# A change to a kernel

A Trainium2 kernel in Tile. Each change is traced through the code before it is run; then its result is given, and at the end why.

## The inputs

From the reference program:

~~~python
D_MODEL = 1024
BATCH = 1
SEQ = 256
DEPTH = 1
CONV_DIM = D_MODEL
CONV_WIDTH = 31
GMLP_DIM = D_MODEL
GMLP_HEADS = 8
GMLP_HEAD_DIM = GMLP_DIM // GMLP_HEADS
CHUNK = 128
N_EXPERTS = 32
TOP_K = 4
D_EXPERT = D_MODEL
SWIGLU_ALPHA = 1.702
SWIGLU_LIMIT = 7.0
MOE_BLOCK = 256
LN_EPS = 1e-5
DEEPNORM_ALPHA = (2.0 * DEPTH) ** 0.25
DEEPNORM_BETA = (8.0 * DEPTH) ** -0.25
N_MOD = 6
IN_WIDTHS = (CONV_DIM, CONV_DIM, GMLP_DIM, GMLP_DIM, D_MODEL, D_MODEL)
IN_DIM = sum(IN_WIDTHS)
IN_SPLITS = tuple(int(s) for s in np.cumsum(IN_WIDTHS)[:-1])
kernel_name = "conformer_gmlp_moe_deepnorm_block"
_first_inputs = setup_inputs
_narrow_inputs = setup_inputs
~~~

The reference program's inputs, by name, type and shape:

~~~text
x: float32 [1, 256, 1024]
c: float32 [1, 1024]
w_ada: float32 [1, 1024, 6144]
b_ada: float32 [1, 6144]
w_in: float32 [1, 1024, 6144]
b_in: float32 [1, 6144]
conv_w: float32 [1, 31, 1024]
conv_b: float32 [1, 1024]
ln_a_g: float32 [1, 1024]
ln_a_b: float32 [1, 1024]
w_pa: float32 [1, 1024, 1024]
b_pa: float32 [1, 1024]
ln_v_g: float32 [1, 1024]
ln_v_b: float32 [1, 1024]
w_s: float32 [1, 8, 128, 128]
b_s: float32 [1, 8, 128]
w_pb: float32 [1, 1024, 1024]
b_pb: float32 [1, 1024]
w_out: float32 [1, 1024, 1024]
b_out: float32 [1, 1024]
post1_g: float32 [1, 1024]
post1_b: float32 [1, 1024]
w_router: float32 [1, 1024, 32]
b_router: float32 [1, 32]
w_up: float32 [1, 32, 1024, 2048]
b_up: float32 [1, 32, 2048]
w_down: float32 [1, 32, 1024, 1024]
b_down: float32 [1, 32, 1024]
post2_g: float32 [1, 1024]
post2_b: float32 [1, 1024]
~~~

## The kernel

This version passes the check below. Parts that the changes do not touch are left out, as marked.

~~~python
from contextlib import ExitStack
import concourse.bass as bass
import concourse.tile as tile
from concourse import mybir
from concourse._compat import with_exitstack
F32 = mybir.dt.float32
F32R = mybir.dt.float32r
BF16 = mybir.dt.bfloat16
I32 = mybir.dt.int32
U32 = mybir.dt.uint32
AF = mybir.ActivationFunctionType
ALU = mybir.AluOpType
AX = mybir.AxisListType
ET = mybir.EngineType
PSUM = bass.MemoryType.PSUM
P = 128
D = 1024
T = 256
KC = D // P
NE = 32
TAPS = 31
EPS = 1e-5
ALPHA = 2.0 ** 0.25
LIMIT = 7.0
SWISH = 1.702
UNITS = 20
NRAW = 4
A0 = 2
WO_WORK = 5
POOL_TILES = (0, 2, 4, 6)
TAPS_PER_STEP = (3, 3, 2, 2, 3, 5, 5, 4)
DBG = None
@with_exitstack
def tile_decoder_block(ctx: ExitStack, tc: tile.TileContext,
                       x, c, w_ada, b_ada, w_in, b_in, conv_w, conv_b, ln_a_g, ln_a_b, w_pa, b_pa,
                       ln_v_g, ln_v_b, w_s, b_s, w_pb, b_pb, w_out, b_out, post1_g, post1_b,
                       w_router, b_router, w_up, b_up, w_down, b_down, post2_g, post2_b, out):
    nc = tc.nc
    V, S, G, PE = nc.vector, nc.scalar, nc.gpsimd, nc.tensor
    cst = ctx.enter_context(tc.tile_pool(name="cst", bufs=1))
    wp = ctx.enter_context(tc.tile_pool(name="wp", bufs=UNITS))
    psz = ctx.enter_context(tc.tile_pool(name="psz", bufs=4, space=PSUM))
    pst = ctx.enter_context(tc.tile_pool(name="pst", bufs=2, space=PSUM))
    psy = ctx.enter_context(tc.tile_pool(name="psy", bufs=2, space=PSUM))
    p1 = tc.tile_pool(name="p1", bufs=1)
    pp1 = p1.__enter__()
    ctx.enter_context(tc.manual_schedule(engines={ET.PE, ET.SP}))
    in_order = tc.manual_schedule(engines={ET.Activation, ET.DVE, ET.Pool})
    in_order.__enter__()
    def dbg(name, ap):
        if DBG is not None:
            DBG(nc, name, ap)
    def unit(name, dtype=F32):
        return wp.tile([P, 2048], dtype, tag="w", name=name)
    def unit_kt(name, dtype=F32):
        return unit(name, dtype).rearrange("p (k t) -> p k t", k=KC)
    def unit_jd(name, dtype=F32):
        return unit(name, dtype).rearrange("p (j d) -> p j d", j=2)
    def kt(t):
        return t.rearrange("p (k t) -> p k t", k=KC)
    def jd(t):
        return t.rearrange("p (j d) -> p j d", j=2)
    def hilo(name):
        return [unit_kt(name + "h", F32R), unit_kt(name + "l", F32R)]
    def ztile(name):
        return psz.tile([P, 512], F32, tag="z", name=name)
    def ttile(name):
        return pst.tile([P, 512], F32, tag="t", name=name)
    def ytile(name):
        return psy.tile([P, 512], F32, tag="y", name=name)
    xt = unit_jd("xt")
    U_a, U_b = unit("U_a"), unit("U_b")
    U_c, U_d, U_e, U_f = unit("U_c"), unit("U_d"), unit("U_e"), unit("U_f")
    acc = unit_kt("acc")
    raws = [unit_kt(f"raw{i}") for i in range(NRAW)]
    hls = [hilo(f"hl{i}") for i in range(2)]
    hT = cT = hilo("hT")
    gT = mT = hilo("gT")
    xn, sgA, h2 = jd(U_a), kt(U_a), jd(U_a)
    sgB, h2T = kt(U_b), kt(U_b)
    vt, uT = jd(U_c), kt(U_d)
    scale2, shift2 = U_c[:, :D], U_d[:, :D]
    wT, bs = [U_e[:, i * D:(i + 1) * D].rearrange("p (h t) -> p h t", h=8) for i in range(2)]
    gate2, bdn = U_e[:, :D], U_e[:NE, D:]
    sg, sq = kt(U_f), kt(U_f)
    plan = [(w_ada, h * T) for h in range(8)]
    taken = [0, 0]
    start_raws = (raws + [acc] + [kt(u) for u in (U_b, U_c, U_d, U_e)])[:8]
    def raw_of(i):
        return start_raws[i] if i < 8 else raws[i % NRAW]
    released = set()
    def fetch():
        while taken[1] < len(plan):
            i = taken[1]
            last = i - NRAW if i >= 8 + NRAW else i % NRAW if i > 7 else None
            if last is not None and last not in released:
                return
            w, col0 = plan[i]
            nc.sync.dma_start(raw_of(i), w[0].rearrange("(k p) n -> p k n", p=P)[:, :, col0:col0 + T])
            taken[1] += 1
    def take(w, col0):
        i = taken[0]
        assert i < taken[1] and plan[i][1] == col0 and plan[i][0].tensor.name == w.tensor.name, (i, col0)
        taken[0] += 1
        return i
    def release(i):
        released.add(i)
        fetch()
    rows = pp1.tile([P, 4, P], F32, name="rows")
    V.memset(rows, 0.0)
    def row_load(dst0, src, i=0):
        n = src.shape[-1] // P
        nc.sync.dma_start(rows[dst0:dst0 + n, i, :], src.rearrange("o (r q) -> (o r) q", q=P))
    crow = pp1.tile([KC, P], F32, name="crow")
    nc.sync.dma_start(crow, c.rearrange("o (r q) -> (o r) q", q=P))
    nc.sync.dma_start(xt, x[0].rearrange("(j p) d -> p j d", p=P))
    row_load(0, b_ada, 3)
    row_load(0, b_in)
# ... lines 119 to 126 left out
    def bcast_row(src, name):
        t = pp1.tile([P, D], F32, tag="bc", name=name, bufs=3)
        nc.sync.dma_start(t, src.to_broadcast([P, D]))
        return t
    zp = pp1.tile([P, KC * (T + TAPS - 1)], F32, name="zp")
# ... lines 132 to 135 left out
    gate1 = pp1.tile([P, D], F32, name="gate1")
    ident = cst.tile([P, P], F32, name="ident")
    G.memset(ident, 0.0)
    G.affine_select(out=ident, in_=ident, compare_op=ALU.not_equal, fill=1.0, base=0,
                    pattern=[[-1, P]], channel_multiplier=1)
    ones = cst.tile([P, P], F32, name="ones")
    V.memset(ones, 1.0)
    esel = cst.tile([P, NE], F32, name="esel")
    V.tensor_reduce(esel, ident.rearrange("p (g e) -> p e g", e=NE), axis=AX.X, op=ALU.add)
    gsel = esel[:, 0:1]
    iota = cst.tile([P, P], F32, name="iota")
    G.iota(iota, pattern=[[1, P]], base=0, channel_multiplier=0, allow_small_or_imprecise_dtypes=True)
    iotap = cst.tile([P, 1], F32, name="iotap")
    G.iota(iotap, pattern=[[0, 1]], base=0, channel_multiplier=1, allow_small_or_imprecise_dtypes=True)
    iotaq = cst.tile([P, 4], F32, name="iotaq")
    G.iota(iotaq, pattern=[[-1, 4]], base=0, channel_multiplier=1, allow_small_or_imprecise_dtypes=True)
    fg, bg, pg, late = [], [], [], []
    def run_late():
        while late:
            late.pop(0)()
    def work(n, p=0):
        for i in range(n):
            for q in (fg, bg, fg, pg):
                if q:
                    q.pop(0)()
        for _ in range(min(4 if p < 48 else 0, len(fg))):
            fg.pop(0)()
    def rsqrt_ops(y, v, t):
        yi = y.bitcast(I32)
        ops = [lambda: V.tensor_scalar(v, v, 0.5, 0.5 * EPS, op0=ALU.mult, op1=ALU.add),
               lambda: V.tensor_scalar(yi, v.bitcast(I32), -0.5, 0x5EF759DF - 2 ** 31, op0=ALU.mult, op1=ALU.add)]
        for _ in range(3):
            if v.shape[-1] == 1:
                ops += [lambda: V.scalar_tensor_tensor(t, y, v, y, op0=ALU.mult, op1=ALU.mult)]
            else:
                ops += [lambda: V.tensor_tensor(t, y, y, ALU.mult), lambda: V.tensor_tensor(t, t, v, ALU.mult)]
            ops += [lambda: V.scalar_tensor_tensor(y, t, 1.5, y, op0=ALU.subtract, op1=ALU.mult)]
        return ops
    def ln_ops(src, name):
        st = cst.tile([P, 2, 6], F32, tag="lnst", name=name + "st", bufs=2)
        mv = cst.tile([P, 4], F32, tag="lnmv", name=name + "mv", bufs=4)
        ops = [lambda q=q: V.bn_stats(st[:, q, :], src[:, q * 512:(q + 1) * 512]) for q in range(2)]
        ops += [lambda: V.bn_aggr(mv[:, 0:2], st)]
        return ops + rsqrt_ops(mv[:, 2:3], mv[:, 1:2], mv[:, 3:4]), mv[:, 0:1], mv[:, 2:3]
    def affine_parts(dst, src, g, b, name):
        ops, mu, rs = ln_ops(src, name)
        hs = [slice(q * 512, (q + 1) * 512) for q in range(2)]
        return ops[:3], ops[3:], [
            lambda q=q: V.scalar_tensor_tensor(dst[:, q], src[:, q], mu, g[:, q], op0=ALU.subtract, op1=ALU.mult)
            for q in hs], [
            lambda q=q: V.scalar_tensor_tensor(dst[:, q], dst[:, q], rs, b[:, q], op0=ALU.mult, op1=ALU.add) for q in hs]
    def weave(a, b):
        out = []
        for i in range(max(len(a), len(b))):
            out += a[i:i + 1] + b[i:i + 1]
        return out
    def affine_ops(dst, src, g, b, name):
        stats, chain, first, second = affine_parts(dst, src, g, b, name)
        return stats + weave(chain, [lambda: None] + first) + second
    def run(ops):
        for f in ops:
            f()
    def flush():
        run(fg)
        fg.clear()
    def both(a, b):
        for f, g in zip(a, b):
            f()
            g()
    def transpose(dst, src):
        PE.transpose(dst, src, ident[:src.shape[0], :src.shape[0]])
    def split_into(dst, k, full):
        S.activation(dst[0][:, k, :], full, AF.Copy)
        late.append(lambda: V.tensor_tensor(dst[1][:, k, :], full, dst[0][:, k, :], ALU.subtract))
    pr = cst.tile([P, 4, P], F32, name="pr")
    cond = cst.tile([P, KC], F32, name="cond")
    modc = cst.tile([P, 16], F32, name="modc")
    def mod_rows(h):
        unit_no = take(w_ada, h * T)
        w = raw_of(unit_no)
        ps = ytile(f"psmod{h}")
        for kk in range(2):
            for g in range(4):
                k = g * 2 + kk
                PE.matmul(ps[g * 32:(g + 1) * 32, :T], cond[:, k:k + 1].to_broadcast([P, 32]),
                          w[:, k, :], start=kk == 0, stop=kk == 1)
        release(unit_no)
        r = pp1.tile([P, T], F32, tag="modr", name=f"modr{h}", bufs=3)
        return r, lambda: S.activation(r, ps[:, :T], AF.Copy)
    def mod_col(h, r):
        tp = ttile(f"tpmod{h}")
        for q in range(2):
            PE.matmul(tp[:, q:q + 1], r[:, q * P:(q + 1) * P], gsel, start=True, stop=True)
        V.scalar_tensor_tensor(modc[:, h * 2:(h + 1) * 2], tp[:, 0:2], 1.0 if h >= 4 else 0.0,
                               pr[:, 3, h * 2:(h + 1) * 2], op0=ALU.add, op1=ALU.add)
    parts = []
    done = {}
    nsplit = [0, None]
    def need(w, col0, n=1):
        ids = []
        for i in range(n):
            ids.append(len(parts))
            parts.append((w, col0 + i * P))
        return ids
    def split_upto(n):
        while nsplit[0] <= min(n, len(parts) - 1):
# ... lines 242 to 244 left out
            if i % 2 == 0:
                nsplit[1] = take(w, col0)
            cs = slice(i % 2 * P, (i % 2 + 1) * P)
            hl = hl_of(i)
            raw = raw_of(nsplit[1])
            S.activation(hl[0][:, :, cs], raw[:, :, cs], AF.Copy)
            def low(i=i, raw=raw, cs=cs, hl=hl, no=nsplit[1]):
                V.tensor_tensor(hl[1][:, :, cs], raw[:, :, cs], hl[0][:, :, cs], ALU.subtract)
                if i % 2:
                    release(no)
            late.append(low)
    special = {}
    def hl_of(i):
        return special.get(i // 2) or hls[i // 2 % 2]
    def mm3(ps, a, b):
        for k in range(KC):
            PE.matmul(ps, a[0][k], b[0][k], start=k == 0, stop=False)
            PE.matmul(ps, a[0][k], b[1][k], start=False, stop=False)
        for k in range(KC):
            PE.matmul(ps, a[1][k], b[0][k], start=False, stop=k == KC - 1)
    def ksl(a, lo, hi):
        return [a[:, k, lo:hi] for k in range(KC)]
    steps = []
    def dense_cm(w, col0, actT, emit, name):
        def mm(ch, part):
            ps = ztile(f"{name}p{ch}")
            c0 = part % 2 * P
            mm3(ps[:, :T], [ksl(a, c0, c0 + P) for a in hl_of(part)], [ksl(a, 0, T) for a in actT])
            return lambda: emit(ch, ps[:, :T])
        return [(ids[0], lambda ch=ch, p=ids[0]: mm(ch, p))
                for ch, ids in ((ch, need(w, col0 + ch * P)) for ch in range(8))]
    def dense_tm(w, col0, actT, emit, name):
        def mm(u, j, part):
            ps = ztile(f"{name}p{u}{j}")
            mm3(ps[:, :T], [ksl(a, j * P, (j + 1) * P) for a in actT], [ksl(a, 0, T) for a in hl_of(part)])
            return lambda: emit(j, u, ps[:, :T])
        out = []
        for u in range(4):
            ids = need(w, col0 + u * T, 2)
            out += [(ids[1], lambda u=u, j=j, p=ids[0]: mm(u, j, p)) for j in range(2)]
        return out
    def run_steps(steps):
        after = None
        for i, (p, f) in enumerate(steps):
# ... lines 289 to 296 left out
            if p is not None:
                work(TAPS_PER_STEP[p // 8] if p < 50 else 2 if p < 56 else 1 if p < 64 else WO_WORK, p)
                run_late()
        if after:
            after()
        run_late()
    def conv_tap(w, k):
        i = w * KC + k
        return pr[:, 1 + i // 124, i % 124:i % 124 + 1]
    def tap(k, w):
        if w == 0:
            V.tensor_scalar(acc[:, k, :], zpv[:, k, 0:T], conv_tap(0, k), pr[:, 0, 48 + k:49 + k],
                            op0=ALU.mult, op1=ALU.add)
        else:
            V.scalar_tensor_tensor(acc[:, k, :], zpv[:, k, w:w + T], conv_tap(w, k), acc[:, k, :],
                                   op0=ALU.mult, op1=ALU.add)
    def pool_tap(k, w):
        if w == 0:
            S.activation(acc[:, k, :], zpv[:, k, 0:T], AF.Identity, scale=conv_tap(0, k), bias=pr[:, 0, 48 + k:49 + k])
        else:
            t = pp1.tile([P, T], F32, tag="ptap", name=f"pt{k}_{w}", bufs=3)
            S.activation(t, zpv[:, k, w:w + T], AF.Copy, scale=conv_tap(w, k))
            G.tensor_tensor(acc[:, k, :], acc[:, k, :], t, ALU.add)
    def emit_gate(ch, ps):
        S.activation(sg[:, ch, :], ps, AF.Sigmoid, bias=pr[:, 0, 8 + ch:9 + ch])
    def emit_val(ch, ps):
        V.scalar_tensor_tensor(zpv[:, ch, TAPS - 1:], ps, pr[:, 0, ch:ch + 1], sg[:, ch, :],
                               op0=ALU.add, op1=ALU.mult)
        for w in range(TAPS):
            if ch in POOL_TILES:
                pg.append(lambda k=ch, w=w: pool_tap(k, w))
            else:
                bg.append(lambda k=ch, w=w: tap(k, w))
    def emit_v(j, u, ps):
        V.tensor_tensor(vt[:, j, u * T:(u + 1) * T], ps, row_bc["bv"][:, u * T:(u + 1) * T], ALU.add)
        late.append(lambda: S.activation(vt[:, j, u * T:(u + 1) * T], vt[:, j, u * T:(u + 1) * T], AF.Gelu))
    def emit_u(ch, ps):
        S.activation(uT[:, ch, :], ps, AF.Gelu, bias=pr[:, 0, 16 + ch:17 + ch])
    def queue_lnv():
        ops = [affine_ops(vt[:, j, :], vt[:, j, :], row_bc["lvg"], row_bc["lvb"], f"lnv{j}") for j in range(2)]
        for p in zip(*ops):
            fg.extend(p)
    def prep_ws():
        G.affine_select(out=ws_raw, in_=ws_raw, compare_op=ALU.is_ge, fill=0.0, base=0,
                        pattern=[[0, 8], [-1, P]], channel_multiplier=1)
    def ws_T(hh):
        tp = ttile(f"tpws{hh}")
        for q in range(4):
            transpose(tp[:, q * P:(q + 1) * P], ws_raw[:, hh * 4 + q, :])
        return lambda: S.activation(wT[:, hh * 4:(hh + 1) * 4, :], tp.rearrange("p (h t) -> p h t", h=4), AF.Copy)
    def mix(h):
        tp = ttile(f"tpmix{h}")
        for j in range(2):
            PE.matmul(tp[:, j * P:(j + 1) * P], vt[:, j, h * P:(h + 1) * P], wT[:, h, :], start=True, stop=True)
        def ev():
            gf = pp1.tile([P, T], F32, tag="chk", name=f"gf{h}", bufs=2)
            V.tensor_tensor(gf.rearrange("p (j t) -> p j t", j=2), tp[:, :T].rearrange("p (j t) -> p j t", j=2),
                            bs[:, h:h + 1, :].to_broadcast([P, 2, P]), ALU.add)
            V.tensor_tensor(gf, gf, uT[:, h, :], ALU.mult)
            split_into(gT, h, gf)
        return ev
    mods = [(dst[:, q * T:(q + 1) * T], 8 + i * 4 + q)
            for i, dst in enumerate((gate1, shift2, scale2, gate2)) for q in range(4)]
    pend = []
    def mod_a():
        dst, h = mods.pop(0)
        r, ev = mod_rows(h)
        pend.append((dst, h, r))
        return ev
    def mod_b():
        dst, h, r = pend.pop(0)
        ps = ytile(f"psbc{h}")
        PE.matmul(ps[:, :T], gsel.to_broadcast([P, P]), r, start=True, stop=False)
        for q in range(2):
            row = h * 2 + q
            PE.matmul(ps[:, q * P:(q + 1) * P], ident[:, row:row + 1].to_broadcast([P, P]), rows[:, 3, :],
                      start=False, stop=q == 1)
        return lambda: S.activation(dst, ps[:, :T], AF.Copy)
    def emit_sig(dst, col):
        return lambda ch, ps: S.activation(dst[:, ch, :], ps, AF.Sigmoid, bias=pr[:, 0, col + ch:col + ch + 1])
    def emit_pb(ch, ps):
        V.scalar_tensor_tensor(sgB[:, ch, :], ps, pr[:, 0, 80 + ch:81 + ch], sgB[:, ch, :], op0=ALU.add, op1=ALU.mult)
    def emit_pa(ch, ps):
        V.scalar_tensor_tensor(sgA[:, ch, :], ps, pr[:, 0, 72 + ch:73 + ch], sgA[:, ch, :], op0=ALU.add, op1=ALU.mult)
        V.tensor_tensor(sgA[:, ch, :], sgA[:, ch, :], sgB[:, ch, :], ALU.add)
        split_into(mT, ch, sgA[:, ch, :])
    row_bc = {}
    wr = cst.tile([P, KC, NE], F32, name="wr")
    br = cst.tile([P, NE], F32, name="br")
    gf0 = cst.tile([P, 1], F32, name="gf0")
    e0i = cst.tile([1, 1], I32, name="e0i")
    kbase = cst.tile([P, 2], F32, name="kbase")
    perm = cst.tile([P, NE], F32, name="perm")
    tabf = cst.tile([1, 40], F32, name="tabf")
    tri = cst.tile([P, P], BF16, name="tri")
    onesb = cst.tile([P, P], BF16, name="onesb")
    def loads_v():
        nc.sync.dma_start(br, b_router.to_broadcast([P, NE]))
        row_bc.update(bv=bcast_row(b_in[:, 3 * D:4 * D], "bv"), lvg=bcast_row(ln_v_g, "lvg"),
                      lvb=bcast_row(ln_v_b, "lvb"))
        nc.sync.dma_start(bs.rearrange("p h t -> p (h t)"), b_s.rearrange("o h t -> o (h t)").to_broadcast([P, D]))
    def loads_out():
        row_bc.update(bout=bcast_row(b_out, "bout"), p1g=bcast_row(post1_g, "p1g"), p1b=bcast_row(post1_b, "p1b"))
        nc.sync.dma_start(wr, w_router[0].rearrange("(p k) e -> p k e", p=P))
    def first_expert():
        V.tensor_scalar(tri, iota, iotap, None, op0=ALU.is_gt)
# ... lines 403 to 405 left out
        g8 = cst.tile([P, 8], F32, name="g8")
        gi = cst.tile([P, 8], U32, name="gi")
# ... lines 408 to 421 left out
    def pads():
        G.memset(zpv[:, :, 0:TAPS - 1], 0.0)
# ... lines 424 to 427 left out
    def mod_at(ch):
        return [[(None, mod_a)], [(None, mod_b)]][ch % 2]
# ... lines 430 to 433 left out
    cm = cst.tile([P, 2, 3], F32, name="cm")
    def chan_sum(src, name):
        ps = ytile(name)
        for kk in range(2):
            for g in range(4):
                PE.matmul(ps[g * 32:(g + 1) * 32, :T], ones[:, 0:32], src[:, g * 2 + kk, :], start=kk == 0, stop=kk == 1)
        csum = pp1.tile([P, T], F32, tag="modr", name=name + "s", bufs=3)
        return csum, lambda: S.activation(csum, ps[:, :T], AF.Copy, scale=-1.0 / D if src is acc else 1.0 / D)
    def to_rows(col, name):
        ps = ytile(name)
        for j in range(2):
            PE.matmul(ps[:, j * P:(j + 1) * P], col[:, j:j + 1].to_broadcast([P, P]), ident, start=True, stop=True)
        return ps[:, :T]
    def conv_done():
        while bg or pg:
            work(1)
    sums = {}
    def conv_mean1():
        sums["mean"], ev = chan_sum(acc, "psmu")
        return ev
    def conv_mean2():
        ps = ytile("psmub")
        PE.matmul(ps[:, :T], gsel.to_broadcast([P, P]), sums["mean"], start=True, stop=True)
        def ev():
            for k in range(KC):
                V.tensor_tensor(acc[:, k, :], acc[:, k, :], ps[:, :T], ALU.add)
                S.activation(sq[:, k, :], acc[:, k, :], AF.Square)
        return ev
    def conv_var0():
        sums["var"], ev = chan_sum(sq, "psvar")
        return ev
    def conv_var1():
        ps = ytile("psvarc")
        for j in range(2):
            PE.matmul(ps[:, j:j + 1], sums["var"][:, j * P:(j + 1) * P], gsel, start=True, stop=True)
        def ev():
            V.tensor_copy(cm[:, :, 0], ps[:, 0:2])
            run(rsqrt_ops(cm[:, :, 1], cm[:, :, 0], cm[:, :, 2]))
        return ev
    def conv_var2():
        ps = to_rows(cm[:, :, 1], "psvarb")
        def ev():
            S.activation(rsw, ps, AF.Copy)
            for k in range(KC):
                fg.append(lambda k=k: conv_a(k))
                if k:
                    fg.append(lambda k=k - 1: conv_b_(k))
            fg.append(lambda: conv_b_(KC - 1))
        return ev
    def conv_a(k):
        V.scalar_tensor_tensor(acc[:, k, :], acc[:, k, :], pr[:, 0, 56 + k:57 + k], rsw, op0=ALU.mult, op1=ALU.mult)
        S.activation(sq[:, k, :], acc[:, k, :], AF.Sigmoid, bias=pr[:, 0, 64 + k:65 + k])
    def conv_b_(k):
        V.scalar_tensor_tensor(acc[:, k, :], acc[:, k, :], pr[:, 0, 64 + k:65 + k], sq[:, k, :],
                               op0=ALU.add, op1=ALU.mult)
        split_into(cT, k, acc[:, k, :])
    def pre_pa():
        flush()
        bout = row_bc["bout"]
        V.tensor_tensor(bout, bout, gate1, ALU.mult)
        for j in range(2):
            fg.append(lambda j=j: V.scalar_tensor_tensor(xt[:, j, :], xt[:, j, :], ALPHA, bout,
                                                         op0=ALU.mult, op1=ALU.add))
        fg.append(lambda: V.tensor_scalar(scale2, scale2, 1.0, None, op0=ALU.add))
# ... lines 498 to 505 left out
    held, held2 = [], []
    def wo_step(j, n, u):
# ... lines 508 to 512 left out
        def ev():
            cols = slice(n * 512, (n + 1) * 512)
            if n == 0:
                wops["ln"] = affine_parts(xt[:, j, :], xt[:, j, :], row_bc["p1g"], row_bc["p1b"], f"lnp{j}")
            stats, chain, first, second = wops["ln"]
            res = [lambda: V.tensor_tensor(yo[n], ps, gate1[:, cols], ALU.mult),
                   lambda: V.tensor_tensor(xt[:, j, cols], yo[n], xt[:, j, cols], ALU.add), stats[n]]
            if n == 0:
                run(weave(held, res))
                held.clear()
                return
            run(weave(res, held2[:2]) + stats[2:] + weave(chain, held2[2:] + first) + second)
            stats, chain, first, second = affine_parts(h2[:, j, :], xt[:, j, :], scale2, shift2, f"ln2{j}")
            run(stats)
            held.extend(chain)
            held2[:] = first + second
        return ev if u else None
    seq += [(wo[n * 4 + u * 2 + 1] if j == 0 else wo[7], lambda j=j, n=n, u=u: wo_step(j, n, u))
            for j in range(2) for n in range(2) for u in range(2)]
    seq += [(None, f) for f in (mod_b, mod_a, mod_a, mod_b, mod_a, mod_b, mod_b)]
    def lookahead(seq, i):
        lim = [q for q, _ in seq[i:] if q is not None][:3]
        return max(seq[i][0], min(lim[-1], seq[i][0] + (2 if seq[i][0] < 63 else 4)))
    upto, nmod = -1, 8
    for i, (p, f) in enumerate(seq):
# ... lines 538 to 548 left out
    V.tensor_tensor(cond, cond, tpc[:, :KC], ALU.mult)
    lnx = [ln_ops(xt[:, j, :], f"ln0{j}") for j in range(2)]
    both(lnx[0][0], lnx[1][0])
    for j in range(2):
        V.tensor_scalar(xn[:, j, :], xt[:, j, :], lnx[j][1], lnx[j][2], op0=ALU.subtract, op1=ALU.mult)
    rs_ = {}
    xps = []
    for h in range(9):
# ... lines 557 to 573 left out
        if h > 4:
            for k in (2 * (h - 5), 2 * (h - 5) + 1):
                hf = pp1.tile([P, T], F32, tag="chk", name=f"hf{k}", bufs=2)
# ... lines 577 to 582 left out
    def reg(i, hi, engs):
        return nc.values_load(tabi[0:1, i:i + 1], min_val=0, max_val=hi, engines=engs)
    def lmax(r, M=256):
        return r * (M // 2 + 1) <= T * 4
    up_b = {}
    def load_expert(r):
        e = reg(r, NE - 1, [ET.SP]) if r else nc.values_load(e0i, min_val=0, max_val=NE - 1, engines=[ET.SP])
        kw = {} if r == 0 else dict(cond=nact_l > r - 1)
        tiles = []
        if lmax(r):
            ub = cst.tile([16, P], F32, tag="ub", name=f"ub{r}", bufs=2)
            nc.sync.dma_start(ub, b_up[0][bass.ds(e, 1)].rearrange("o (c q) -> (o c) q", q=P), **kw)
            up_b[r] = ub, cst.tile([P, 16], F32, tag="ubT", name=f"ubT{r}", bufs=2)
        for h in range(2):
            for q in range(4):
                t = unit(f"u{r}{h}{q}").rearrange("p (k a n) -> p k a n", k=2, a=2)
                nc.sync.dma_start(t.rearrange("p k a n -> p (k a) n"), w_up[0][bass.ds(e, 1)].rearrange(
                    "o (p k) (a n) -> p (o k a) n", p=P, a=2)[:, q * 4:(q + 1) * 4, h * 512:(h + 1) * 512], **kw)
                tiles.append(t)
        for q in range(4):
            t = unit(f"d{r}{q}").rearrange("p (k n) -> p k n", k=2)
            nc.sync.dma_start(t, w_down[0][bass.ds(e, 1), q * T:(q + 1) * T, :].rearrange(
                "o (k p) n -> p (o k) n", p=P), **kw)
            tiles.append(t)
        return tiles
    run_steps(seq)
    flush()
    run_late()
    first = load_expert(0)
    p1.__exit__(None, None, None)
    wk = ctx.enter_context(tc.tile_pool(name="wk", bufs=1))
    zb = [ztile(f"zb{i}") for i in range(4)]
    tb = [ttile(f"tb{i}") for i in range(2)]
    yb = [ytile(f"yb{i}") for i in range(2)]
    xh, xl = hT
    aTh, aTl = gT
    (xmh, amh), (xml, aml) = [[t[:, :, i * P:(i + 1) * P] for i in range(2)] for t in gT]
    bup = wk.tile([P, 512], F32, name="bup")
    nc.gpsimd.dma_start(bup, b_up[0].rearrange("e (q n) -> (e q) n", n=512))
    nc.gpsimd.dma_start(bdn, b_down[0])
    stage = [[t.rearrange("p k t -> p (k t)")[:, i * D:(i + 1) * D] for t in hls[0]] for i in range(2)]
    def parts_ahead(srcs):
        def part(i):
            hi, lo = [t[:, i % 2 * 512:(i % 2 + 1) * 512] for t in stage[i // 2 % 2]]
            S.activation(hi, srcs[i], AF.Copy)
            V.tensor_tensor(lo, srcs[i], hi, ALU.subtract)
            return hi, lo
        done = [part(i) for i in range(3)]
        for i in range(len(srcs)):
            if i + 3 < len(srcs):
                done.append(part(i + 3))
            yield done[i]
    def up_parts(U):
        return parts_ahead([U[k // 2][:, k % 2, a, :] for k in range(KC) for a in range(2)])
    def down_parts(Dt):
        return parts_ahead([Dt[k // 2][:, k % 2, n * 512:(n + 1) * 512] for k in range(KC) for n in range(2)])
    def h2_T(j):
        js = slice(j * P, (j + 1) * P)
        vs = []
        for i, tp in enumerate((tb, yb)[j]):
            for k in range(4):
                transpose(tp[:, k * P:(k + 1) * P], h2[:, j, i * 4 + k:D:KC])
            vs.append((slice(i * 4, i * 4 + 4), tp.rearrange("p (k t) -> p k t", k=4)))
        for dst in (h2T, xh):
            for ks, v in vs:
                S.activation(dst[:, ks, js], v, AF.Copy)
        return [lambda ks=ks, v=v: V.tensor_tensor(xl[:, ks, js], v, xh[:, ks, js], ALU.subtract) for ks, v in vs]
    run(weave(held, [lambda: None] * 2 + held2[:2] + h2_T(0)) + held2[2:])
    early = up_parts(first[0:4])
    early_w = next(early)
    run(h2_T(1))
    dbg("x1", xt)
    dbg("h2", h2)
    logits = cst.tile([P, 2, NE], F32, name="logits")
    lgT = wk.tile([P, T], F32, name="lgT")
    m8 = cst.tile([P, 2, 8], F32, name="m8")
    i8 = cst.tile([P, 2, 8], U32, name="i8")
    i8f = cst.tile([P, 2, 4], F32, name="i8f")
    ew = cst.tile([P, 2, 4], F32, name="ew")
    es = cst.tile([P, 2, 2], F32, name="es")
    wd = cst.tile([P, 2, NE], F32, name="wd")
    oh = cst.tile([P, 4, NE], F32, name="oh")
    wdT = wk.tile([NE, T], F32, name="wdT")
    cnt = cst.tile([NE, 4], F32, name="cnt")
    mkT = wk.tile([NE, T], F32, name="mkT")
    cmp = cst.tile([NE, NE], F32, name="cmp")
    wR = cst.tile([P, 2, NE], F32, name="wR")
    trow = cst.tile([1, 4, NE], F32, name="trow")
    tabi = cst.tile([1, 40], I32, name="tabi")
    mR = cst.tile([P, 2, NE], BF16, name="mR")
    pos = cst.tile([P, 2, NE], F32, name="pos")
    sel = wk.tile([P, 4, NE], F32, name="sel")
    def top_experts():
        for kk in range(2):
            for g in range(4):
                PE.matmul(tb[0][g * NE:(g + 1) * NE, :T], wr[:, g * 2 + kk, :], h2T[:, g * 2 + kk, :],
                          start=kk == 0, stop=kk == 1)
        S.activation(lgT, tb[0][:, :T], AF.Copy)
        yield
        for j in range(2):
            PE.matmul(tb[1][:, j * NE:(j + 1) * NE], lgT[:, j * P:(j + 1) * P], esel, start=True, stop=True)
        V.tensor_tensor(logits, tb[1][:, :2 * NE].rearrange("p (j e) -> p j e", j=2),
                        br[:, None, :].to_broadcast([P, 2, NE]), ALU.add)
        for j in range(2):
            V.max(m8[:, j, :], logits[:, j, :])
            V.max_index(i8[:, j, :], m8[:, j, :], logits[:, j, :])
            V.tensor_scalar(ew[:, j, :], m8[:, j, 0:4], m8[:, j, 0:1], None, op0=ALU.subtract)
        V.tensor_copy(i8f, i8[:, :, 0:4])
        S.activation(ew, ew, AF.Exp)
        V.tensor_reduce(es[:, :, 0], ew, axis=AX.X, op=ALU.add)
        V.reciprocal(es[:, :, 1], es[:, :, 0])
        V.tensor_tensor(ew, ew, es[:, :, 1:2].to_broadcast([P, 2, 4]), ALU.mult)
        for j in range(2):
            for q in range(4):
                V.tensor_scalar(oh[:, q, :], iota[:, :NE], i8f[:, j, q:q + 1], ew[:, j, q:q + 1],
                                op0=ALU.is_equal, op1=ALU.mult)
            V.tensor_tensor(oh[:, 0:2, :], oh[:, 0:2, :], oh[:, 2:4, :], ALU.add)
            V.tensor_tensor(wd[:, j, :], oh[:, 0, :], oh[:, 1, :], ALU.add)
    def counts():
        for j in range(2):
            transpose(yb[0][:NE, j * P:(j + 1) * P], wd[:, j, :])
    def counts_v():
        V.tensor_copy(wdT, yb[0][:NE, :T])
        V.tensor_scalar(mkT, wdT, 0.0, None, op0=ALU.is_gt)
        V.tensor_reduce(cnt[:, 0:1], mkT, axis=AX.X, op=ALU.add)
        V.scalar_tensor_tensor(cnt[:, 1:2], cnt[:, 0:1], 64.0, kbase[:NE, 0:1], op0=ALU.mult, op1=ALU.add)
    def ranks():
        PE.matmul(yb[1][:NE, :NE], cnt[:, 1:2].to_broadcast([NE, NE]), ident[:NE, :NE], start=True, stop=True)
    def ranks_v():
        V.tensor_scalar(cmp, yb[1][:NE, :NE], cnt[:, 1:2], None, op0=ALU.is_gt)
        V.tensor_reduce(cnt[:, 2:3], cmp, axis=AX.X, op=ALU.add)
        V.tensor_scalar(perm[:NE, :], iota[:NE, :NE], cnt[:, 2:3], None, op0=ALU.is_equal)
    def tables():
        PE.matmul(tb[0][0:1, :NE], cnt[:, 0:1], perm[:NE, :], start=True, stop=True)
        PE.matmul(tb[0][0:1, NE:2 * NE], iotap[:NE, :], perm[:NE, :], start=True, stop=True)
        for j in range(2):
            PE.matmul(tb[1][:, j * NE:(j + 1) * NE], wdT[:, j * P:(j + 1) * P], perm[:NE, :], start=True, stop=True)
        PE.matmul(yb[0][:, :NE], iotap[:NE, 0:1].to_broadcast([NE, P]), perm[:NE, :], start=True, stop=True)
    def tables_v():
        V.tensor_copy(trow[:, 0:2, :], tb[0][0:1, :2 * NE].rearrange("p (a e) -> p a e", a=2))
        V.tensor_copy(tabf[:, 0:NE], trow[:, 1, :])
        for q, lim in enumerate((0.0, 32.0, 64.0, 128.0)):
            V.tensor_scalar(trow[:, 2, 1:], trow[:, 0, 1:], lim, None, op0=ALU.is_gt)
            V.tensor_reduce(tabf[:, 32 + q:33 + q], trow[:, 2, 1:], axis=AX.X, op=ALU.add)
        V.tensor_copy(tabi, tabf)
    def weights_v():
        V.tensor_copy(wR, tb[1][:, :2 * NE].rearrange("p (j e) -> p j e", j=2))
        V.tensor_scalar(mR, wR, 0.0, None, op0=ALU.is_gt)
        for q in range(4):
            V.tensor_scalar(sel[:, q, :], yb[0][:, :NE], 4.0, iotaq[:, q:q + 1], op0=ALU.mult, op1=ALU.is_equal)
    def positions():
        pp = yb[1]
        PE.matmul(pp[:, 0:NE], tri, mR[:, 0, :], start=True, stop=True)
        PE.matmul(pp[:, NE:2 * NE], tri, mR[:, 1, :], start=True, stop=False)
        PE.matmul(pp[:, NE:2 * NE], onesb, mR[:, 0, :], start=False, stop=True)
    def positions_v():
        V.tensor_scalar(pos, wR, 0.0, 1000.0, op0=ALU.is_le, op1=ALU.mult)
        V.tensor_tensor(pos, pos, yb[1][:, :2 * NE].rearrange("p (j e) -> p j e", j=2), ALU.add)
    def up_bias(r):
        transpose(yb[0][:, :16], up_b[r][0])
    def up_bias_v(r):
        V.tensor_copy(up_b[r][1], yb[0][:, :16])
    def down_biases():
        for n in range(2):
            for j in range(2):
                PE.matmul((tb, yb)[n][j], wdT[:, j * P:(j + 1) * P], bdn[:, n * 512:(n + 1) * 512], start=True, stop=True)
    def down_biases_v(n, j):
        cols = slice(n * 512, (n + 1) * 512)
        t = wk.tile([P, 512], F32, tag="gsl"[j], name=f"bd{j}{n}", bufs=1)
        V.tensor_tensor(t, (tb, yb)[n][j], gate2[:, cols], ALU.mult)
        V.scalar_tensor_tensor(yacc[:, j, cols], xt[:, j, cols], ALPHA, t, op0=ALU.mult, op1=ALU.add)
    yacc = xt
    gate2w = wk.tile([P, D], F32, name="gate2w")
    cengs = [ET.PE, ET.Activation, ET.DVE]
    def preload():
        t = cst.tile([P, 1], F32, tag="pre", name="pre", bufs=2)
        S.activation(t, gsel, AF.Sigmoid)
    def spread(ops, n):
        return [ops[i:i + n] for i in range(0, len(ops), n)]
    def large_up(banks, ahead, w, between):
        for i in range(2 * KC):
            k, a = i // 2, i % 2
            w = w or next(ahead)
            for c in range(4):
                o = banks[c][:, a * T:(a + 1) * T]
                ws = [t[:, c * P:(c + 1) * P] for t in w]
                PE.matmul(o, ws[0], xh[:, k, :], start=i == 0, stop=False)
                PE.matmul(o, ws[0], xl[:, k, :], start=False, stop=False)
                PE.matmul(o, ws[1], xh[:, k, :], start=False, stop=i == 2 * KC - 1)
            w = None
            run(between[i] if i < len(between) else [])
    def large_act(r, h, banks):
        nm, bT = f"e{r}L{h}", up_b[r][1]
        ops = []
        for i in range(0, 4, 2):
            g, s, l = [wk.tile([P, 512], F32, tag=t, name=f"{nm}{t}{i}") for t in "gsl"]
            g2, l2 = [t.rearrange("p (c t) -> p c t", c=2) for t in (g, l)]
            cs = slice(h * 4 + i, h * 4 + i + 2)
            def lin(c, src, g2=g2, l2=l2):
                cc, z = h * 4 + c, src
                return [lambda: V.tensor_scalar(g2[:, c % 2], z[:, :T], bT[:, cc:cc + 1], LIMIT,
                                                op0=ALU.add, op1=ALU.min),
                        lambda: V.tensor_scalar(l2[:, c % 2], z[:, T:], bT[:, 8 + cc:9 + cc], LIMIT,
                                                op0=ALU.add, op1=ALU.min)]
            ops += lin(i, banks[i]) + lin(i + 1, banks[i + 1]) + [
                lambda g=g, s=s: S.activation(s, g, AF.Sigmoid, scale=SWISH),
                lambda l=l: V.tensor_scalar(l, l, -LIMIT, 1.0, op0=ALU.max, op1=ALU.add),
                lambda g=g, s=s: V.tensor_tensor(g, g, s, ALU.mult),
                lambda g=g, l=l: V.tensor_tensor(g, l, g, ALU.mult),
                lambda g2=g2, cs=cs: S.activation(aTh[:, cs, :], g2, AF.Copy),
                lambda g2=g2, cs=cs: V.tensor_tensor(aTl[:, cs, :], g2, aTh[:, cs, :], ALU.subtract)]
        return ops
    def large_down(r, Dt, between):
        nm = f"e{r}Ly"
        for i, w in enumerate(down_parts(Dt)):
            k, n = i // 2, i % 2
            for j in range(2):
                js = slice(j * P, (j + 1) * P)
                o = zb[j * 2 + n]
                PE.matmul(o, aTh[:, k, js], w[0], start=k == 0, stop=False)
                PE.matmul(o, aTh[:, k, js], w[1], start=False, stop=False)
                PE.matmul(o, aTl[:, k, js], w[0], start=False, stop=k == KC - 1)
            run(between[i] if i < len(between) else [])
        for j in range(2):
            for n in range(2):
                cols = slice(n * 512, (n + 1) * 512)
                t = wk.tile([P, 512], F32, tag="gsl"[n], name=f"{nm}t{j}{n}")
                V.scalar_tensor_tensor(t, zb[j * 2 + n], wR[:, j, r:r + 1], gate2w[:, cols],
                                       op0=ALU.mult, op1=ALU.mult)
                V.tensor_tensor(yacc[:, j, cols], yacc[:, j, cols], t, ALU.add)
    def one_hots(r):
        Gt = wk.tile([P, 2, P], F32, tag="G", name=f"G{r}", bufs=2)
        Gw = wk.tile([P, 2, P], F32, tag="Gw", name=f"Gw{r}", bufs=2)
        for j in range(2):
            V.tensor_scalar(Gt[:, j, :], iota, pos[:, j, r:r + 1], None, op0=ALU.is_equal)
        for j in range(2):
            V.tensor_scalar(Gw[:, j, :], iota, pos[:, j, r:r + 1], wR[:, j, r:r + 1],
                            op0=ALU.is_equal, op1=ALU.mult)
        return Gt, Gw
    def hilo_of(dst, ks, src):
        S.activation(dst[0][:, ks, :], src, AF.Copy)
        V.tensor_tensor(dst[1][:, ks, :], src, dst[0][:, ks, :], ALU.subtract)
    def gather(r, M, Gt, Gw, xT, gwT):
        ng = P // M
        tps = [t.rearrange("p (k m) -> p k m", k=4) for t in tb]
        for kp in range(2):
            for k in range(4):
                for j in range(2):
                    PE.matmul(tps[kp][:, k, :M], h2[:, j, kp * 4 + k:D:KC], Gt[:, j, :M], start=j == 0, stop=j == 1)
        if M == P:
            for kp in range(2):
                hilo_of((xmh, xml), slice(kp * 4, kp * 4 + 4), tps[kp])
        else:
            V.tensor_copy(xT[:, 0:4, :M], tps[0][:, :, :M])
            S.activation(xT[:, 4:8, :M], tps[1][:, :, :M], AF.Copy)
        tp = yb[0]
        for j in range(2):
            for g in range(ng):
                PE.matmul(tp[g * M:(g + 1) * M, j * P:(j + 1) * P], Gw[:, j, :M], ident, start=True, stop=True)
        return lambda: V.tensor_copy(gwT, tp[:, :T].rearrange("p (j t) -> p j t", j=2))
    def swiglu(r, h, M, zs, act):
        C = 512 * M // P
        g, s, l = [wk.tile([P, 512], F32, tag=t, name=f"e{r}M{M}{h}{t}")[:, :C] for t in "gsl"]
        V.tensor_scalar(g, zs[0], LIMIT, None, op0=ALU.min)
        S.activation(s, g, AF.Sigmoid, scale=SWISH)
        V.tensor_scalar(l, zs[1], LIMIT, -LIMIT, op0=ALU.min, op1=ALU.max)
        V.tensor_tensor(g, g, s, ALU.mult)
        V.scalar_tensor_tensor(act[:, h, :C], l, 1.0, g, op0=ALU.add, op1=ALU.mult)
    def small_up(r, U, h, M, xT, act, mid=None):
        ng = P // M
        C = 512 // ng
# ... lines 854 to 865 left out
    def medium_up(r, U, h, pieces):
# ... lines 867 to 869 left out
        for a in range(2):
            PE.matmul(zs[a], sel[:, a * 2 + h, r:r + 1].to_broadcast([P, P]), bup, start=True, stop=False)
        for k in range(KC):
            for a in range(2):
# ... lines 874 to 879 left out
    def medium_T(act, h):
        for b in range(4):
            transpose(tb[h][:, b * P:(b + 1) * P], act[:, h, b * P:(b + 1) * P])
        hilo_of((amh, aml), slice(h * 4, h * 4 + 4), tb[h].rearrange("p (k m) -> p k m", k=4))
    def medium_down(r, Dt, act, gwT, Y):
        ahead = down_parts(Dt)
        for k in range(KC):
            if k == 4:
                medium_T(act, 1)
            for n in range(2):
                w = next(ahead)
                PE.matmul(yb[n], amh[:, k, :], w[0], start=k == 0, stop=False)
                PE.matmul(yb[n], amh[:, k, :], w[1], start=False, stop=False)
                PE.matmul(yb[n], aml[:, k, :], w[0], start=False, stop=k == KC - 1)
            if k == 0:
                swiglu(r, 1, P, zb[2:4], act)
        scatter(gwT, Y)
    def act_T(r, aT, act, h, M):
        nb = 4 * M // P
        tp = tb[h]
        for b in range(nb):
            transpose(tp[:, b * P:(b + 1) * P], act[:, h, b * P:(b + 1) * P])
        V.tensor_copy(aT[:, h * 4:(h + 1) * 4, :M].rearrange("p (g b) m -> p b g m", b=nb),
                      tp[:, :nb * P].rearrange("p (b g m) -> p b g m", b=nb, g=P // M))
    def small_down(r, Dt, M, act, aT, gwT, Y):
        ng, nb = P // M, 4 * M // P
        py = yb
        for h in range(2):
            if h:
                act_T(r, aT, act, 1, M)
            for n in range(2):
                cols = slice(n * 512, (n + 1) * 512)
                for b in range(nb):
                    for g in range(ng):
                        k = h * 4 + g * nb + b
                        PE.matmul(py[n][g * M:(g + 1) * M, :], aT[:, k, :M], Dt[k // 2][:, k % 2, cols],
                                  start=h == 0 and b == 0, stop=h == 1 and b == nb - 1)
        scatter(gwT, Y)
    def scatter(gwT, Y):
        for n in range(2):
            cols = slice(n * 512, (n + 1) * 512)
            V.tensor_tensor(Y[:, cols], yb[n], gate2w[:, cols], ALU.mult)
            for j in range(2):
                ps = zb[n * 2 + j]
                PE.matmul(ps, gwT[:, j, :], Y[:, cols], start=True, stop=True)
                V.tensor_tensor(yacc[:, j, cols], yacc[:, j, cols], ps, ALU.add)
    def arms(r, f):
        def nest(lst):
            if not lst:
                return
            (cond, M), rest = lst[0], lst[1:]
            with tc.If(cond) as cm:
                f(M)
            if rest:
                with cm.Else():
                    nest(rest)
# ... lines 936 to 940 left out
    def expert(r, W, hot, nxt):
        Gt, Gw = hot
        xy = wk.tile([P, D], F32, tag="xy", name=f"xy{r}")
        xT = xy.rearrange("p (k m) -> p k m", k=KC)
        gwT = wk.tile([P, 2, P], F32, tag="gwT", name=f"gwT{r}")
        aT = wk.tile([P, KC, P], F32, tag="aT", name=f"aT{r}")
        act = wk.tile([P, 2, 512], F32, tag="act", name=f"act{r}")
        def up0(M):
            preload()
            if M == 256:
                up_bias(r)
                up_bias_v(r)
                return large_up(zb, up_parts(W[0:4]), None, [])
            ev = gather(r, M, Gt, Gw, xT, gwT)
            if M == P:
                return medium_up(r, W[0:4], 0, {0: ev})
            small_up(r, W[0:4], 0, M, xT, act)
            ev()
        def up1(M):
            preload()
            if M == 256:
                return large_up(tb + yb, up_parts(W[4:8]), None, spread(large_act(r, 0, zb), 2))
            if M == P:
                return medium_up(r, W[4:8], 1, {0: lambda: swiglu(r, 0, P, zb[0:2], act), 4: lambda: medium_T(act, 0)})
            small_up(r, W[4:8], 1, M, xT, act, lambda: act_T(r, aT, act, 0, M))
        def down(M):
            if M >= P:
                preload()
            if M == P:
                return medium_down(r, W[8:12], act, gwT, xy)
            if M == 256:
                return large_down(r, W[8:12], spread(large_act(r, 1, tb + yb), 3))
            small_down(r, W[8:12], M, act, aT, gwT, xy)
        arms(r, up0)
        arms(r, up1)
        hot = one_hots(nxt) if nxt is not None else None
        arms(r, down)
        return hot
    order = [0, 8, 9, 1, 10, 2, 11, 3, 12, 4, 13, 5, 14, 6, 7, 15] + list(range(16, NE))
    top = top_experts()
    next(top)
    up_bias(0)
    large_up(zb, early, early_w, [[lambda: next(top, None)], [lambda: up_bias_v(0)]] + [[]] * A0 + [[f] for f in (
        counts, counts_v, ranks, ranks_v, tables, tables_v, weights_v, positions, positions_v)])
    dbg("dt", tabi)
    nact_l = reg(32, NE - 1, [ET.SP])
    loaded = {1: load_expert(order[1])}
    large_up(tb + yb, up_parts(first[4:8]), None, spread(large_act(0, 0, zb), 2))
    V.tensor_copy(gate2w, gate2)
    large_down(0, first[8:12], spread(large_act(0, 1, tb + yb), 3) + [[], [down_biases], []] + [
        [lambda n=n, j=j: down_biases_v(n, j)] for n in range(2) for j in range(2)])
    in_order.__exit__(None, None, None)
    state = dict(hot=one_hots(order[1]))
    nact = reg(32, NE - 1, cengs + [ET.SP])
    n32, n64, n128 = [reg(33 + q, NE - 1, cengs) for q in range(3)]
    def slot(s):
        if s + 1 in stops or s + 1 == NE:
            nxt = None
        else:
            nxt = order[s + 1]
            loaded[s + 1] = load_expert(nxt)
        state["hot"] = expert(order[s], loaded.pop(s), state["hot"], nxt)
    def tail(s):
        with tc.If(nact > order[s] - 1):
            loaded[s] = load_expert(order[s])
            state["hot"] = one_hots(order[s])
            while True:
                slot(s)
                s += 1
                if s in stops or s == NE:
                    break
            if s < NE:
                tail(s)
    stops = (16, 18, 20, 24)
    for s in range(1, stops[0]):
        slot(s)
    tail(stops[0])
    pg2 = unit("pg2").rearrange("p (a d) -> p a d", a=2)
    p2g, p2b = pg2[:, 0], pg2[:, 1]
    S.dma_start(p2g, post2_g.to_broadcast([P, D]))
    S.dma_start(p2b, post2_b.to_broadcast([P, D]))
    for j in range(2):
        run(affine_ops(yacc[:, j, :], yacc[:, j, :], p2g, p2b, f"lnf{j}"))
        nc.sync.dma_start(out[0, j * P:(j + 1) * P, :], yacc[:, j, :])
_INS = ["x", "c", "w_ada", "b_ada", "w_in", "b_in", "conv_w", "conv_b", "ln_a_g", "ln_a_b", "w_pa", "b_pa",
        "ln_v_g", "ln_v_b", "w_s", "b_s", "w_pb", "b_pb", "w_out", "b_out", "post1_g", "post1_b",
        "w_router", "b_router", "w_up", "b_up", "w_down", "b_down", "post2_g", "post2_b"]
_OUTS = [((1, T, D), "float32")]
def kernel(**inputs):
    import numpy as _np
    import concourse.bacc as _bacc
    import concourse.tile as _tile
    from concourse import mybir as _mybir
    from concourse.bass_utils import run_bass_kernel_spmd as _run
    nc = _bacc.Bacc("TRN2", target_bir_lowering=False, num_devices=1)
    arrays, args = {}, []
    for name in _INS:
        a = _np.ascontiguousarray(inputs[name])
        arrays[f"in_{name}_dram"] = a
        args.append(nc.dram_tensor(f"in_{name}_dram", a.shape, _mybir.dt.from_np(a.dtype), kind="ExternalInput").ap())
    for i, (shape, dtype) in enumerate(_OUTS):
        dt = _mybir.dt.from_np(_np.dtype(dtype))
        args.append(nc.dram_tensor(f"out_{i}_dram", shape, dt, kind="ExternalOutput").ap())
    with _tile.TileContext(nc) as tc:
        tile_decoder_block(tc, *args)
    r = _run(nc, [arrays], core_ids=[0])
    got = tuple(r.results[0][f"out_{i}_dram"] for i in range(len(_OUTS)))
    return got[0]
~~~

## The check

Each version is built for the chip and then run in the instruction-level simulator with its race detector on. The run must end, and the outputs must be finite and agree with the reference within bounds. A version can fail by a data race, a semaphore race, a deadlock, NaN or inf, wrong values, a read of memory that it has not written, or a refusal by the build. The simulator fills memory that was never written with NaN and refuses most reads of bytes that still belong to an earlier tile. Tile gives a tile its slot at its first write; tiles of one tag take their slots in the order in which the code first writes them, while other ready work may be reordered; a deadlock over slots is found when the kernel is built.

## Change 1, to the kernel above

~~~diff
--- before.py
+++ after.py
@@ -25,7 +25,8 @@
 SWISH = 1.702
 UNITS = 20
 NRAW = 4
-A0 = 2
+A0 = 1
+BIAS_AT = 8
 WO_WORK = 5
 POOL_TILES = (0, 2, 4, 6)
 TAPS_PER_STEP = (3, 3, 2, 2, 3, 5, 5, 4)
@@ -746,11 +747,12 @@
         for n in range(2):
             for j in range(2):
                 PE.matmul((tb, yb)[n][j], wdT[:, j * P:(j + 1) * P], bdn[:, n * 512:(n + 1) * 512], start=True, stop=True)
-    def down_biases_v(n, j):
-        cols = slice(n * 512, (n + 1) * 512)
-        t = wk.tile([P, 512], F32, tag="gsl"[j], name=f"bd{j}{n}", bufs=1)
-        V.tensor_tensor(t, (tb, yb)[n][j], gate2[:, cols], ALU.mult)
-        V.scalar_tensor_tensor(yacc[:, j, cols], xt[:, j, cols], ALPHA, t, op0=ALU.mult, op1=ALU.add)
+        for n in range(2):
+            cols = slice(n * 512, (n + 1) * 512)
+            for j in range(2):
+                t = wk.tile([P, 512], F32, tag="gsl"[j], name=f"bd{j}{n}", bufs=1)
+                V.tensor_tensor(t, (tb, yb)[n][j], gate2w[:, cols], ALU.mult)
+                V.tensor_tensor(yacc[:, j, cols], yacc[:, j, cols], t, ALU.add)
     yacc = xt
     gate2w = wk.tile([P, D], F32, name="gate2w")
     cengs = [ET.PE, ET.Activation, ET.DVE]
@@ -809,7 +811,10 @@
                 t = wk.tile([P, 512], F32, tag="gsl"[n], name=f"{nm}t{j}{n}")
                 V.scalar_tensor_tensor(t, zb[j * 2 + n], wR[:, j, r:r + 1], gate2w[:, cols],
                                        op0=ALU.mult, op1=ALU.mult)
-                V.tensor_tensor(yacc[:, j, cols], yacc[:, j, cols], t, ALU.add)
+                if r:
+                    V.tensor_tensor(yacc[:, j, cols], yacc[:, j, cols], t, ALU.add)
+                else:
+                    V.scalar_tensor_tensor(yacc[:, j, cols], xt[:, j, cols], ALPHA, t, op0=ALU.mult, op1=ALU.add)
     def one_hots(r):
         Gt = wk.tile([P, 2, P], F32, tag="G", name=f"G{r}", bufs=2)
         Gw = wk.tile([P, 2, P], F32, tag="Gw", name=f"Gw{r}", bufs=2)
@@ -987,8 +992,7 @@
     loaded = {1: load_expert(order[1])}
     large_up(tb + yb, up_parts(first[4:8]), None, spread(large_act(0, 0, zb), 2))
     V.tensor_copy(gate2w, gate2)
-    large_down(0, first[8:12], spread(large_act(0, 1, tb + yb), 3) + [[], [down_biases], []] + [
-        [lambda n=n, j=j: down_biases_v(n, j)] for n in range(2) for j in range(2)])
+    large_down(0, first[8:12], spread(large_act(0, 1, tb + yb), 3))
     in_order.__exit__(None, None, None)
     state = dict(hot=one_hots(order[1]))
     nact = reg(32, NE - 1, cengs + [ET.SP])
@@ -1014,6 +1018,8 @@
     stops = (16, 18, 20, 24)
     for s in range(1, stops[0]):
         slot(s)
+        if s == BIAS_AT:
+            down_biases()
     tail(stops[0])
     pg2 = unit("pg2").rearrange("p (a d) -> p a d", a=2)
     p2g, p2b = pg2[:, 0], pg2[:, 1]
~~~

### Trace

1. The diff, hunk by hunk.
- Hunk 1: `A0` goes from 2 to 1, so `counts` … `positions_v` move one trip earlier in the first `large_up` (PSUM `tb`, `yb`). New constant `BIAS_AT = 8`.
- Hunk 2: `down_biases_v` is merged into `down_biases`. It now reads `gate2w` instead of `gate2` and does `yacc += t`. Touches `tb`, `yb`, `wdT`, `bdn` (`U_e[:NE, D:]`), tags "g" and "s" of `wk`.
- Hunk 3: `large_down` with r = 0 writes `yacc = ALPHA*xt + t`.
- Hunk 4: the bias steps leave the `between` list of `large_down(0, ...)`.
- Hunk 5: `down_biases()` is called after `slot(8)`.

2. Hunk 1, does the shorter list break an order? `between` was 2 + 2 + 9 = 13 entries and is now 12, against 16 trips.
- i=0 runs `next(top, None)`, which writes `wd` and uses `tb[1]`.
- i=1 runs `up_bias_v(0)`, which reads `yb[0][:, :16]`.
- i=2 is empty.
- i=3 runs `counts`, which transposes `wd` into `yb[0]`, after the read at i=1.
- i=11 runs `positions_v`.

The traced order of the nine functions is unchanged, and `wd` is written at i=0, before i=3. Only timing moves.

3. Hunk 3, arithmetic. Old: `yacc = ALPHA*xt + gate2*bias`, then `+=` every expert. New: `yacc = ALPHA*xt + t0`, then `+=` experts, with the bias added after slot 8.
- `yacc` is `xt`, and each (j, n) column block is scaled once, in place.
- `order` holds 0 only at s = 0, which is never passed to `slot`, so the `else` branch is traced once.
- The old form multiplied by `gate2`; `gate2w` is its copy by `V.tensor_copy(gate2w, gate2)`.

The sum is the same up to fp32 order.

4. Hunk 4, what goes with the removed steps? `large_act(0, 1, ...)` gives 2 × (4 + 6) = 20 ops, spread in 7 entries over i = 0..6. `aTh[:, 4:6]` is written by i=3 and `aTh[:, 6:8]` at i=6; the k=4 matmuls start at i=8. The removed entries sat at i = 8 and 10..13. Among the printed lines they held the last read of `U_e`, through `bdn` and `gate2`. Without them the last early read of `U_e` is the `gate2w` copy, but hunk 5 adds a much later one.

5. Hunk 5, PSUM and operands.
- After `slot(8)` the arms of expert `order[8] = 12` are closed.
- The four matmuls write `tb[0]`, `tb[1]`, `yb[0]`, `yb[1]`, each [128, 512] fp32, one bank, with `start=True, stop=True`.
- Every later use of those banks begins with a matmul that sets `start` (`start=j == 0`, `start=k == 0`, `start=i == 0`).
- Each VectorE op has at most one PSUM input, `gate2w` being in SBUF.
- `wdT` is written once, by `counts_v`, and `wk` has one tile of that name.
- `bdn` is written by `nc.gpsimd.dma_start(bdn, b_down[0])`; nothing printed writes `U_e` after that.

The contents read are the intended ones as long as `U_e` keeps its slot.

6. Tags "g" and "s" have one slot each. In `down_biases`, bd00 takes "g", bd10 takes "s", bd01 takes "g" after the add that reads bd00, and bd11 follows bd10. All of these are VectorE ops, and the last earlier users lie in finished `If` blocks. No cycle forms here.

7. The moved read keeps `U_e` alive through slot 8. Does tag "w" still have room? `UNITS = 20`. The units created at the start are `xt` 1, `U_a`..`U_f` 6, `acc` 1, `raws` 4, `hls` 4, `hT` 2, `gT` 2, which is exactly 20. `load_expert` takes 8 + 4 = 12 units.
Live through the expert loop in the passing code:
- `xt` (`yacc`)
- `U_a` (`h2`, read in `gather`)
- `hT` 2 (`xh`, `xl`, read in `large_up`)
- `gT` 2 (`aTh`, `xmh`, `amh`)
- `hls[0]` 2 (`stage`)

That is 8. Free are `U_b`..`U_f` 5, `acc` 1, `raws` 4, `hls[1]` 2, which is 12. So 8 + 12 = 20 matches the constant with no spare slot. With `U_e` held, 11 slots rotate.

8. This count first bites at expert 0. `first = load_expert(0)` writes u000..u013, then d00..d03, on SP in manual order.
- At that point `U_a` (`h2`), `U_b` (`h2T`, not yet read by the router), `U_c` and `U_d` (`scale2`, `shift2`, read in `held2`) and `U_e` are live.
- Free at once are `acc`, `raws`, `U_f`, `hls[1]`, which is 8, enough for both up halves.
- d00..d03 wait for `U_c`, `U_d`, `U_b` and u000, whose last reads all lie outside any `If`.

In the passing code `U_e` was held until `large_down(0)` too, so expert 0 never had it. Expert 0 completes.

9. Steady state with 11 slots. Does an expert need all 12 units at once? The work is split in three: `arms(r, up0)` reads `W[0:4]`, `arms(r, up1)` reads `W[4:8]`, `arms(r, down)` reads `W[8:12]`. Each is a discrete block that needs only 4 units.
- Expert 8 (s=1): its loads wait for units of expert 0. u800..u803 get slots as `first[0:8]` are released by the two `large_up` calls. The rest get slots by the end of `large_down(0)`, except the twelfth, d83, which waits until up0 of expert 8 releases `W[0:4]`.
- up0 needs only the first four units, which are already loaded, so it runs. d83 then loads and `down` can start.
- `slot(1)` traces `load_expert(9)` before `expert(8)`, so SP holds d83 and then u900, and so on. u900..u902 take the other three slots freed by up0. u903 and the next three take slots from up1. The next four wait on `down(8)`, which needs d80..d83, all earlier on SP, and the twelfth, d93, waits until up0 of expert 9.
- The middle trip s=5 and the trip s=8 repeat this, one unit behind.

The arms run on `cengs` (PE, ACT, DVE), the engines `n32`, `n64`, `n128` are loaded for. SP's waits point only at blocks whose units are earlier in its queue. The arm conditions are left out of `arms`, as are parts of `small_up` and `medium_up`.

10. Could `U_e` itself be waited on in a cycle? Tile takes slots from a free pool at first write, so no load is bound to `U_e`'s slot while others free up. `down_biases` on PE waits for `down(12)` only. After it, `U_e` is released and 12 slots rotate. The tail's `with tc.If(nact > order[s] - 1)`, which loads 12 units per expert inside the block, starts at s = 16, well after s = 8. `pg2` comes after the tail.

11. The call now sits after `in_order.__exit__`, so ACT and DVE work may be reordered, while PE stays in manual order. The adds into `yacc` are read-modify-writes of one tile. Tile tracks them against the `If` blocks on either side. The call is at top level, outside any condition, so it runs once whatever `nact` is.

12. Weighing.
- The arithmetic is unchanged (step 3).
- The operands are legal and written before use (step 5).
- The riskiest new access is the late read of `bdn`, which holds `U_e` and leaves 11 slots for 12-unit experts. It closes at `arms(r, up0)`, which reads only `W[0:4]` and frees them before the twelfth unit is needed.
- A slot deadlock at build is the leading residual risk, since the pool has no slack and part of `arms` is left out.

The printed lines show no cycle, so the version is expected to pass.

Verdict before the run: it passes the check (chance of passing: 77 in 100).

### Result

The version deadlocked.

~~~text
DeadlockException: Deadlock detected!
Tile G1_5529 (needed by I-5531, InstTensorScalarPtr from kernel.py::822) is waiting for a slot of tag 'G' of pool 'wk' (bufs=2); all of that tag's slots are held by G8_4371, G9_4890.
Tile Gw1_5530 (needed by I-5533, InstTensorScalarPtr from kernel.py::824) is waiting for a slot of tag 'Gw' of pool 'wk' (bufs=2); all of that tag's slots are held by Gw8_4372, Gw9_4891.
Tile d83_3951 (needed by I-3952, InstDMACopy from kernel.py::605) is waiting for a slot of tag 'w' of pool 'wp' (bufs=20); all of that tag's slots are held by U_a_78, U_e_82, d80_3945, d81_3947, d82_3949, gTh_95, gTl_96, hTh_93, hTl_94, hl0h_89, hl0l_90, u800_3929, u801_3931, u802_3933, u803_3935, u810_3937, u811_3939, u812_3941, u813_3943, xt_77.
If the tiles on a line above must be live at the same time, raise bufs= for their tag or give some of them another tag.
  line 1050, in kernel: with _tile.TileContext(nc) as tc:
~~~

## Trying a fix

All 20 units of tag "w" are held: eight long-lived, `U_e`, and eleven of expert 8, so its twelfth, d83, waits. G1 and Gw1 wait because expert 8's `up0` has not released G8 and Gw8. Step 9 let `up0` run first, but `nact = reg(32, NE - 1, cengs + [ET.SP])` also loads on SP, in manual order behind d83. Likely this load ties PE to SP, so `up0` on PE cannot start and nothing frees a unit. Hunk 5's late read of `bdn`, a view of `U_e`, set it off. A repair must restore twelve slots. Moving the register load alone would leave eleven; loading `b_down` late into the slot of tag "xy" frees `U_e` and needs no additional SBUF.

~~~diff
--- before.py
+++ after.py
@@ -621,5 +621,4 @@
     bup = wk.tile([P, 512], F32, name="bup")
     nc.gpsimd.dma_start(bup, b_up[0].rearrange("e (q n) -> (e q) n", n=512))
-    nc.gpsimd.dma_start(bdn, b_down[0])
     stage = [[t.rearrange("p k t -> p (k t)")[:, i * D:(i + 1) * D] for t in hls[0]] for i in range(2)]
     def parts_ahead(srcs):
@@ -745,4 +744,6 @@
         V.tensor_copy(up_b[r][1], yb[0][:, :16])
     def down_biases():
+        bdn = wk.tile([P, D], F32, tag="xy", name="bdw")[:NE]
+        nc.gpsimd.dma_start(bdn, b_down[0])
         for n in range(2):
             for j in range(2):
~~~

`U_e` is now last read by the `gate2w` copy, so all twelve units of expert 8 fit after expert 0 and SP reaches the `nact` load. The new risk is tag "xy", with one slot: `bdw` must wait for expert 12's `down`, and expert 4's xy for the four bias matmuls. That order agrees with the PE order, so no cycle is expected. The late adds outside the in-order section remain the smaller risk. Chance of passing: 86 in 100.

The patched version passed the check.

The pass confirms that the late `bdn` read caused the shortage; that `nact` ties PE to SP stays likely, since how that load is lowered is not printed and part of `arms` is left out. The patch cures the fault, though it was not run on a chip. It gives up the early load of `b_down`, which now waits for expert 12's "xy". The outer `bdn` view is left unused, and moving the `nact` load ahead of `load_expert(order[1])` was not tested. So "A repair must restore twelve slots" was not shown: eleven may be enough if `up0` can run while `d83` waits.

## Why change 1 failed

By the check, a tile gets its slot at its first write, and a view such as `bdn` keeps the whole unit until its last read. On an engine in manual order, a write that waits for a slot also stops what is traced behind it. In the original kernel the last read of `U_e` lay inside `large_down(0, ...)`, so 8 + 12 = 20 fitted before any `If`.

On a chip. The build stops while the instructions are being ordered, so no program exists and nothing reaches a chip.

The trace in hindsight. Step 7 counted correctly (11 slots for 12 units) and step 9 named `d83` as the unit that waits. Step 9 then closed the suspicion with "up0 needs only the first four units, which are already loaded, so it runs". It checked up0's tile operands only, and assumed that the block depends on nothing queued on SP behind `d83`.

No step listed SP's instructions between `d83` and `u900`, of which the `nact` load is one. "The arms run on `cengs`" cited `n32`, `n64`, `n128` and skipped `nact` one line above.

Step 10 made the same error: its "no load is bound to `U_e`'s slot while others free up" assumes that others free up, but none of the 20 holders did, and `U_e` is one of them. Step 12 repeated the false closure. The counts in steps 2, 4 and 7 hold, and the run of the patched version showed no second fault.

To carry over. When a moved read lengthens the life of a tile in a tag whose slots are exactly used up, find the first load that loses its slot and list everything behind it on that in-order queue, register loads shared with other engines included. Count on later work, in an `If` block or not, to free the slot only if it depends on none of those.
